# A change to a kernel

A Trainium2 kernel in raw Bass. Each change is traced through the code before it is run; then its result is given, and at the end why.

## The inputs

From the reference program:

~~~python
D_MODEL = 1024
BATCH = 1
SEQ = 512
DEPTH = 1
D_A = D_MODEL
CONV_A_WIDTH = 3
D_R = (D_MODEL * 5) // 4
N_RG_BLOCKS = 10
RG_BLOCK = D_R // N_RG_BLOCKS
CONV_R_WIDTH = 4
RG_C = 8.0
SPLITS = (D_A, 2 * D_A, 3 * D_A, 3 * D_A + D_R, 3 * D_A + 2 * D_R, 3 * D_A + 2 * D_R + D_MODEL)
D_IN = 3 * D_A + 2 * D_R + 2 * D_MODEL
N_EXPERTS = 16
N_GROUPS = 4
EXPERTS_PER_GROUP = N_EXPERTS // N_GROUPS
TOP_K = 2
D_FF_EXPERT = D_MODEL // 2
DN_ALPHA = (2.0 * DEPTH) ** 0.25
DN_BETA = (8.0 * DEPTH) ** -0.25
LN_EPS = 1e-5
kernel_name = 'hybrid_conv_rglru_grouped_moe_deepnorm'
_drawn_inputs = setup_inputs
def setup_inputs(seed: int = 0) -> dict:
    key = jax.random.key(seed)
    ks = jax.random.split(key, 24)
    def nrm(k, shape, scale):
        return jax.random.normal(k, shape, jnp.float32) * scale
    u = jax.random.uniform(ks[10], (DEPTH, D_R), jnp.float32, minval=0.9, maxval=0.999)
    p = u ** (1.0 / RG_C)
    rg_lambda = jnp.log(p) - jnp.log1p(-p)
    return {
        'x': nrm(ks[0], (BATCH, SEQ, D_MODEL), 1.0),
        'w_in': nrm(ks[1], (DEPTH, D_MODEL, D_IN), D_MODEL ** -0.5),
        'conv_a_w': nrm(ks[2], (DEPTH, CONV_A_WIDTH, D_A), CONV_A_WIDTH ** -0.5),
        'w_branch_a': nrm(ks[3], (DEPTH, D_A, D_MODEL), DN_BETA * D_A ** -0.5),
        'conv_r_w': nrm(ks[4], (DEPTH, CONV_R_WIDTH, D_R), CONV_R_WIDTH ** -0.5),
        'conv_r_b': nrm(ks[5], (DEPTH, D_R), 0.01),
        'w_rg_a': nrm(ks[6], (DEPTH, N_RG_BLOCKS, RG_BLOCK, RG_BLOCK), RG_BLOCK ** -0.5),
        'b_rg_a': nrm(ks[7], (DEPTH, N_RG_BLOCKS, RG_BLOCK), 0.01),
        'w_rg_x': nrm(ks[8], (DEPTH, N_RG_BLOCKS, RG_BLOCK, RG_BLOCK), RG_BLOCK ** -0.5),
        'b_rg_x': nrm(ks[9], (DEPTH, N_RG_BLOCKS, RG_BLOCK), 0.01),
        'rg_lambda': rg_lambda,
        'w_branch_r': nrm(ks[11], (DEPTH, D_R, D_MODEL), DN_BETA * D_R ** -0.5),
        'w_out': nrm(ks[12], (DEPTH, D_MODEL, D_MODEL), DN_BETA * D_MODEL ** -0.5),
        'ln1_g': 1.0 + nrm(ks[13], (DEPTH, D_MODEL), 0.02),
        'ln1_b': nrm(ks[14], (DEPTH, D_MODEL), 0.02),
        'w_router': nrm(ks[15], (D_MODEL, N_EXPERTS), D_MODEL ** -0.5),
        'b_router': nrm(ks[16], (N_EXPERTS,), 0.01),
        'w_exp_gate': nrm(ks[17], (DEPTH, N_EXPERTS, D_MODEL, D_FF_EXPERT), D_MODEL ** -0.5),
        'w_exp_up': nrm(ks[18], (DEPTH, N_EXPERTS, D_MODEL, D_FF_EXPERT), D_MODEL ** -0.5),
        'w_exp_down': nrm(ks[19], (DEPTH, N_EXPERTS, D_FF_EXPERT, D_MODEL), DN_BETA * D_FF_EXPERT ** -0.5),
        'ln2_g': 1.0 + nrm(ks[20], (DEPTH, D_MODEL), 0.02),
        'ln2_b': nrm(ks[21], (DEPTH, D_MODEL), 0.02),
    }
def setup_inputs(seed=0):
    import zlib
    import numpy as np
    out = dict(_drawn_inputs(seed))
    spreads = {}
    factors = {'b_rg_a': 84.043, 'b_rg_x': 32.393, 'ln2_g': 25.722, 'ln2_b': 23.947, 'conv_r_b': 2.717}
    for name, (base, spread) in spreads.items():
        noise = np.random.default_rng([zlib.crc32(name.encode()), seed]).standard_normal(out[name].shape)
        drawn = base * np.exp(spread * noise) if base else spread * noise
        out[name] = __import__('jax').numpy.asarray(drawn.astype(out[name].dtype))
    for name, factor in factors.items():
        out[name] = (out[name] * factor).astype(out[name].dtype)
    return out
~~~

## The kernel

This version passes the check below. Parts that the changes do not touch are left out, as marked.

~~~python
from contextlib import ExitStack
import concourse.bass as bass
from concourse import mybir
P = 128
F32 = mybir.dt.float32
F32R = mybir.dt.float32r
BF16 = mybir.dt.bfloat16
I32 = mybir.dt.int32
U32 = mybir.dt.uint32
ACT = mybir.ActivationFunctionType
ALU = mybir.AluOpType
AX = mybir.AxisListType.X
# ... lines 13 to 19 left out
        self.eng, self.sem, self.n = eng, sem, 0
    def link(self, ins):
        ins.then_inc(self.sem, 1)
        self.n = self.n + 1
        self.eng.wait_ge(self.sem, self.n)
# ... lines 25 to 30 left out
def trunk_moe(nc, x, w_in, conv_a_w, w_branch_a, conv_r_w, conv_r_b, w_rg_a, b_rg_a, w_rg_x, b_rg_x,
              rg_lambda, w_branch_r, w_out, ln1_g, ln1_b, w_router, b_router,
              w_exp_gate, w_exp_up, w_exp_down, ln2_g, ln2_b, out):
    _, S, D = x.shape
    DR = conv_r_b.shape[1]
    NE, DF = w_exp_gate.shape[1], w_exp_gate.shape[3]
    GRP = 4
    NG = NE // GRP
    KD, KR, KF = D // P, DR // P, DF // P
    TT = S // P
    ALPHA = 2.0 ** 0.25
    BLOCKS = NE + (2 * S - 1) // (P + 1)
    ROWS = 2 * S
    assert (S, D, DR, NE, DF) == (512, 1024, 1280, 16, 512)
    COL_H, COL_B, COL_C = 0, D, 2 * D
# ... lines 46 to 55 left out
    HALVES = 2
    SH = S // HALVES
    CHUNKS = HALVES * KD // 2
# ... lines 59 to 64 left out
    x1d = nc.dram_tensor("x1d", (ROWS + P, D), F32, kind="Internal").ap()
    ys = nc.dram_tensor("ys", (ROWS + P, D), F32, kind="Internal").ap()
    tab = nc.dram_tensor("tab", (BLOCKS * P, 2), I32, kind="Internal").ap()
    with ExitStack() as ctx:
        base = (nc.sbuf_base + 31) // 32 * 32
        def at(name, kib, shape, dt=F32):
            return nc.alloc_sbuf_tensor_at(name, shape, dt, offset=base + int(kib * KIB))
        def sem(name):
            return ctx.enter_context(nc.semaphore(name))
# ... lines 74 to 86 left out
        rows = at("rows", 102, [P, P])
# ... lines 88 to 100 left out
        x1 = at("x1", 186, [P, TT, D])
        ident = at("ident", 202, [P, P])
        before = at("before", 202.5, [P, P])
        ones = at("ones", 203, [P, P])
        chan = at("chan", 203.5, [P, P])
        wr = at("wr", 204, [P, KD, NE])
        decay = at("decay", 204.5, [P, 8, KR])
        brow = at("brow", 204.875, [P, NE])
        iota_e = at("iota_e", 204.9375, [P, NE])
# ... lines 110 to 113 left out
        slots = at("slots", 206.25, [P, P], BF16)
# ... lines 115 to 117 left out
        plan = at("plan", 205.25, [P, 8], I32)
        pick0 = at("pick0", 204.84375, [P, 4], U32)
        cur = at("cur", 205.28125, [P, 2], I32)
        keys = at("keys", 205.3125, [P, 3, TT])
        tokid = at("tokid", 205.375, [P, TT, 2], BF16)
# ... lines 123 to 128 left out
        chosen = at("chosen", 155.75, [P, 2, TT, NE])
# ... lines 130 to 160 stand in the diff
        small_landed = sem("small_landed")
        masks = sem("masks")
# ... lines 163 to 208 left out
        o_l = sem("o_l")
        o_done = sem("o_done")
        ln1_landed = sem("ln1_landed")
# ... lines 212 to 217 stand in the diff
        logit_done = sem("logit_done")
# ... lines 219 to 223 left out
        plan_done = sem("plan_done")
# ... lines 225 to 231 stand in the diff
        scat = sem("scat")
        lists_landed = sem("lists_landed")
        cur_landed = sem("cur_landed")
        dve_step = sem("dve_step")
# ... lines 236 to 240 left out
        d_lo = sem("d_lo")
# ... lines 242 to 247 stand in the diff
        silu_done = sem("silu_done")
        h_done = sem("h_done")
        h_t = sem("h_t")
        h_h = sem("h_h")
        h_l = sem("h_l")
# ... lines 253 to 260 left out
        C_CA = lambda k, j: k * KD + j
# ... lines 262 to 268 stand in the diff
                if s < 4:
                    sp.wait_ge(gu_lo, b * 4 + (s - 3))
                else:
                    sp.wait_ge(d_lo, b * 2 + (s - 5))
            if expert is not None:
                sp.wait_ge(gu_lo, 4 * NE)
            e = b if expert is None else expert
            w = (w_exp_gate, w_exp_up, w_exp_down)[s // 2]
            w = w[0, e] if isinstance(e, int) else w[0, ds(e, 1)].rearrange("a k n -> (a k) n")
            if s < 4:
                src = w.rearrange("(k p) n -> p k n", p=P)[:, 4 * (s % 2):4 * (s % 2) + 4, :]
            else:
                src = w.rearrange("(k p) n -> p k n", p=P)[:, :, (s - 4) * DF:(s - 3) * DF]
            sp.dma_start(est[s][:], src).then_inc(e_landed[s], 16)
        @block.sync
        def _(sp):
# ... lines 285 to 309 left out
            for src, n in ((conv_a_w[0].rearrange("k (j c) -> (k j) c", c=P), 3 * KD),
# ... lines 311 to 317 stand in the diff
            load_rg(1, 1)
            sp.dma_start(wr[:], w_router.rearrange("(k p) e -> p k e", p=P)).then_inc(small_landed, 16)
            sp.dma_start(brow[:], b_router.rearrange("(a e) -> a e", a=1).to_broadcast([P, NE])
                         ).then_inc(small_landed, 16)
# ... lines 322 to 351 left out
            for s in range(2):
                load_expert(sp, 0, s)
# ... lines 354 to 372 stand in the diff
            with sp.Fori(3, NE) as b:
# ... lines 374 to 399 left out
        def _(pool):
# ... lines 401 to 419 left out
            nc.gpsimd.iota(tokid[:, :, 1], pattern=[[P, TT]], base=0, channel_multiplier=0,
                           allow_small_or_imprecise_dtypes=True).then_inc(masks, 1)
            nc.gpsimd.iota(vacant[:, :, 0], pattern=[[1, P]], base=ROWS,
                           channel_multiplier=0).then_inc(masks, 1)
            nc.gpsimd.memset(vacant[:, :, 1], 0).then_inc(masks, 1)
            pool.wait_ge(masks, 10)
            pool.wait_ge(tile_done, 20)
            pool.dma_start(tab.rearrange("(b p) w -> b p w", p=P), vacant[0:BLOCKS]).then_inc(tab_cleared, 16)
# ... lines 428 to 459 stand in the diff
                if b >= 4:
# ... lines 461 to 463 left out
            pool.wait_ge(plan_done, 2)
# ... lines 465 to 481 left out
        def _(pe):
# ... lines 483 to 508 left out
            pe.wait_ge(xt_lo, 2)
# ... lines 510 to 516 stand in the diff
                for k in range(K):
# ... lines 518 to 521 left out
                    mm = pe.matmul(bank, s_lo[:, k, :], m_hi[:, k, :], start=False, stop=(k == K - 1))
# ... lines 523 to 563 left out
            for N0, bank, moving, read, K in (
# ... lines 565 to 569 left out
                if N0 == N_GA:
# ... lines 571 to 576 stand in the diff
                n = KR if N0 == N_YR else KD
# ... lines 578 to 581 left out
                with pe.Fori(1, n // 2) as i:
# ... lines 583 to 589 stand in the diff
                for k in range(KD):
                    if t == 0:
                        if h == 0:
# ... lines 593 to 642 stand in the diff
                for q in range(t):
# ... lines 644 to 646 left out
            for q in range(TT):
                mm = pe.matmul(psB[1][:, TT * NE:(TT + 1) * NE], ones_b[:], sel[:, q, :],
                               start=(q == 0), stop=(q == TT - 1))
            mm.then_inc(pos_done, 1)
            def rows_t(b, p, landed, count):
                pe.wait_ge(landed, count)
                if not (isinstance(b, int) and b == 0):
                    pe.wait_ge(xe_l, b)
                for k in range(KD):
# ... lines 656 to 672 stand in the diff
                pe.wait_ge(h_done, b + 1)
                if not first:
                    pe.wait_ge(h_l, b)
                for k in range(KF):
                    mm = pe.transpose(psC[1][:, 0, k * P:(k + 1) * P], hb[:, k * P:(k + 1) * P], ident[:])
                mm.then_inc(h_t, 1)
            def down(b, first=False):
                pe.wait_ge(h_l, b + 1)
                for s in range(2):
# ... lines 682 to 684 left out
                    for k in range(KF):
                        pe.matmul(psB[s], hT_hi[:, k, :], ehi[4 + s][:, k, :], start=(k == 0), stop=False)
                        pe.matmul(psB[s], hT_hi[:, k, :], elo[4 + s][:, k, :], start=False, stop=False)
# ... lines 688 to 708 stand in the diff
                gate_up(b)
                rows_t(b + 1, p, landed, count)
                down(b - 1)
# ... lines 712 to 718 stand in the diff
            hidden_t(NE - 1)
            down(NE - 1)
            pe.wait_ge(plan_done, 2)
# ... lines 722 to 742 left out
        def _(act):
# ... lines 744 to 805 left out
            with act.Fori(0, KD // 2) as i:
                for q in range(2):
                    j, m = 2 * i + q, 3 * q
                    N = lambda n: (6 * i + (N_A + m + n), 3 * i + (N_A + m + n) // 2)
# ... lines 810 to 878 left out
            def e_round(b, s, first=False):
                act.wait_ge(e_landed[s], b * 16 + 16)
                if not first:
                    if s < 4:
                        act.wait_ge(gu_used, b * 4 + (s - 3))
                    else:
# ... lines 885 to 893 stand in the diff
            o_round(4)
# ... lines 895 to 897 left out
            e_round(0, 1, first=True)
# ... lines 899 to 924 stand in the diff
                    act.wait_ge(h_done, b)
                A(sg[:], psA[0], ACT.Silu).then_inc(silu_done, 1)
            def hidden_round(b, first=False):
                act.wait_ge(h_t, b + 1)
                if not first:
                    act.wait_ge(d_used, b * 2)
                A(hT_hi[:], psC[1][:, 0, :].rearrange("p (k c) -> p k c", c=P), ACT.Copy).then_inc(h_h, 1)
            def y_out(b, s):
                act.wait_ge(d_used, b * 2 + (s + 1))
                if b < 2:
                    act.wait_ge(lists_landed, 16)
                else:
# ... lines 937 to 957 stand in the diff
            y_out(NE - 2, 0)
# ... lines 959 to 963 left out
            act.wait_ge(plan_done, 2)
# ... lines 965 to 983 left out
        def _(dve):
# ... lines 985 to 1066 left out
            def gated_conv(i):
                for q in range(2):
                    j, m = 2 * i + q, 3 * q
                    N = 6 * i + (N_A + m)
# ... lines 1071 to 1089 left out
            def branch_a(i):
                for p in range(2):
                    lo(2 * i + (N_BA + p + 2), p)
                    if p == 0:
                        dve.wait_ge(sq_done, i + 1)
                        q = ds(i * QC, QC)
                        chain.link(V.scalar_tensor_tensor(tf[:, q], zf[:, q], 1.0, tf[:, q], ALU.add, ALU.mult))
# ... lines 1097 to 1102 stand in the diff
                    chain.link(V.tensor_tensor_scan(_tile(zbuf, j), _tile(zbuf, j), _tile(ibuf, j), 0.0,
# ... lines 1104 to 1107 left out
                    V.scalar_tensor_tensor(tmp[1][:], tmp[5][:], 1.0 / GELU_A, yr[p][:],
                                           ALU.add, ALU.mult).then_inc(y_q, 1)
# ... lines 1110 to 1126 left out
            def gr(i, last):
                for p in range(2):
                    lo(2 * i + (N_GR + p + 2), p, K=KR if last else KD)
# ... lines 1130 to 1135 stand in the diff
                h, q = c // (KD // 2), c % (KD // 2)
                dve.wait_ge(o_h, c + 1)
                V.tensor_tensor(o_lo[h][:, 2 * q:2 * q + 2, :], o_st[c % 3][:], o_hi[h][:, 2 * q:2 * q + 2, :],
                                ALU.subtract).then_inc(o_l, 1)
# ... lines 1140 to 1150 left out
            def e_rest(b, s):
                if s < 4:
                    dve.wait_ge(gu_hi, b * 4 + (s + 1))
                else:
                    dve.wait_ge(d_hi, b * 2 + (s - 3))
                V.tensor_tensor(elo[s][:], est[s][:], ehi[s][:], ALU.subtract).then_inc(gu_lo if s < 4 else d_lo, 1)
# ... lines 1157 to 1163 stand in the diff
                chain.link(V.bn_aggr(st1[:, t, 12:14], st1[:, t, 0:12].rearrange("p (a c) -> p a c", c=6)))
                V.tensor_scalar(st1[:, t, 14:15], st1[:, t, 13:14], LN_EPS, 0.25, ALU.add, ALU.mult).then_inc(var_done, 1)
                dve.wait_ge(std_done, t + 1)
                chain.link(V.reciprocal(st1[:, t, 16:17], st1[:, t, 15:16]))
# ... lines 1168 to 1177 stand in the diff
            def variance(u, n, count, eps=LN_EPS):
                dve.wait_ge(stats_done, count)
                for v in range(u, u + n):
                    ins = V.bn_aggr(stat[:, 24 + 2 * v:26 + 2 * v],
                                    stat[:, 12 * v:12 * v + 12].rearrange("p (a c) -> p a c", c=6))
                chain.link(ins)
                for v in range(u, u + n):
                    ins = V.tensor_scalar(stat[:, 28 + v:29 + v], stat[:, 25 + 2 * v:26 + 2 * v], eps, 0.25,
# ... lines 1186 to 1211 left out
            dve.wait_ge(ln1_landed, 32)
# ... lines 1213 to 1220 stand in the diff
                chain.link(V.tensor_tensor(o, a, b, op))
            def red(o, a, op):
                chain.link(V.tensor_reduce(o, a, AX, op))
            ex, iota3 = r16[1], iota_e[:].unsqueeze(1).to_broadcast([P, TT, NE])
            lb, inside = r16[2], r16[4]
            def beats(o, v):
                o = o[:].rearrange("p g (a b) -> p g a b", b=4)
                for d, mine, other in ((1, o[:, :, 0:3, 0], o[:, :, 0:3, 3]),
# ... lines 1229 to 1231 left out
                    ins = V.tensor_tensor(other, v[:, :, d:4], v[:, :, 0:4 - d], ALU.is_gt)
# ... lines 1233 to 1241 stand in the diff
            red(r16[3][:].rearrange("p t e -> p (t e)"), won_e[:].rearrange("p g (e c) -> p (g e) c", c=3), ALU.add)
# ... lines 1243 to 1251 left out
            dve.wait_ge(sel_done, 1)
# ... lines 1253 to 1258 stand in the diff
            at_pos = psB[1][:, 0:TT * NE].rearrange("p (t e) -> p t e", e=NE)
# ... lines 1260 to 1281 stand in the diff
            chain.link(V.tensor_tensor_scan(inc, ones[:, 0:NE], ext, 0.0, ALU.mult, ALU.add))
# ... lines 1283 to 1290 left out
            V.tensor_reduce(rowsum[:, 0, :], row[:], AX, ALU.max)
# ... lines 1292 to 1297 stand in the diff
            tt(paid[0][:], r16[8][:], r16[3][:], ALU.mult)
# ... lines 1299 to 1303 left out
            dve.wait_ge(masks, 6)
            for n in range(2):
# ... lines 1306 to 1319 stand in the diff
                V.tensor_tensor(xe_lo[:], psC[0][:].rearrange("p a (k c) -> p (a k) c", c=P), xe_hi[:],
                                ALU.subtract).then_inc(xe_l, 1)
            def hidden(b, first=False):
                dve.wait_ge(silu_done, b + 1)
                dve.wait_ge(gu_used, b * 4 + 4)
                if not first:
                    dve.wait_ge(h_t, b)
                V.tensor_tensor(hb[:], sg[:], psA[1], ALU.mult).then_inc(h_done, 1)
            def hidden_rest(b):
# ... lines 1329 to 1351 stand in the diff
            hidden_rest(NE - 1)
            e_rest(NE - 1, 5)
            dve.wait_ge(plan_done, 2)
# ... lines 1355 to 1408 left out
~~~

## The check

Each version is built for the chip and then run in the instruction-level simulator with its race detector on. The run must end, and the outputs must be finite and agree with the reference within bounds. A version can fail by a data race, a semaphore race, a deadlock, NaN or inf, wrong values, a read of memory that it has not written, or a refusal by the build. The simulator fills memory that was never written with NaN and refuses most reads of bytes that still belong to an earlier tile.

## Change 1, to the kernel above

~~~diff
--- before.py
+++ after.py
@@ -130,31 +130,37 @@
         rowsum = at("rowsum", 161.75, [P, 2, TT])
         x1T = at("x1T", 170, [P, TT, KD, P])
         ln1_gb = [at("ln1_g", 92, [P, D]), at("ln1_b", 72, [P, D])]
+        wr_b = at("wr_b", 202.5, [P, KD, NE])
+        folded = at("folded", 207.3125, [P, 2, NE])
+        shift = at("shift", 207.4375, [P, TT, NE])
         o_st = [at(f"o_st{p}", 174 + 4 * p, [P, 2, S]) for p in range(3)]
         o_hi = [at(f"o_hi{h}", o, [P, KD, S], F32R) for h, o in enumerate([76, 106])]
         o_lo = [at(f"o_lo{h}", o, [P, KD, S], F32R) for h, o in enumerate([0, 122])]
         st1 = at("st1", 207, [P, TT, 20])
-        est = [at(f"est{s}", o, [P, 4, DF]) for s, o in enumerate([16, 24, 0, 8, 32, 40])]
-        ehi = [at(f"ehi{s}", o, [P, 4, DF], F32R) for s, o in enumerate([48, 64, 76, 106, 122, 170])]
-        elo = [at(f"elo{s}", o, [P, 4, DF], F32R) for s, o in enumerate([56, 96, 84, 114, 130, 178])]
+        est = [at(f"est{s}", o, [P, 4, DF]) for s, o in enumerate([16, 24, 32, 40, 106, 114])]
+        ehi = [at(f"ehi{s}", o, [P, 4, DF], F32R) for s, o in enumerate([48, 64, 76, 0, 122, 170])]
+        elo = [at(f"elo{s}", o, [P, 4, DF], F32R) for s, o in enumerate([56, 96, 84, 8, 130, 178])]
         xe = [at("xe0", 138, [P, D]), at("xe1", 92, [P, D])]
         xe_hi = at("xe_hi", 142, [P, KD, P], F32R)
         xe_lo = at("xe_lo", 146, [P, KD, P], F32R)
+        xe1_hi = at("xe1_hi", 162, [P, KD, P], F32R)
+        xe1_lo = at("xe1_lo", 166, [P, KD, P], F32R)
         sg = at("sg", 150, [P, DF])
         hb = at("hb", 152, [P, DF])
         hT_hi = at("hT_hi", 154, [P, KF, P], F32R)
         hT_lo = at("hT_lo", 156, [P, KF, P], F32R)
         yb = [at("yb0", 158, [P, D]), at("yb1", 72, [P, D])]
         ln2_gb = at("ln2_gb", 162, [P, 2, D])
-        chosen_by = at("chosen_by", 151, [P, 3, TT, P], BF16)
+        chosen_by = at("chosen_by", 152, [P, 2, TT, P], BF16)
+        first_by = at("first_by", 150, [P, TT, P])
         yg = at("yg", 0, [P, 2, TT, D])
         pairs = [ctx.enter_context(nc.psum_tensor(f"ps{n}", [P, 2, S], F32)) for n in "CDAB"]
         psC = pairs[0:2]
         psA, psB = ([pair[:, i, :] for i in range(2)] for pair in pairs[2:4])
         ps6 = [psC[0][:, 0, :], psC[0][:, 1, :], psC[1][:, 0, :], psC[1][:, 1, :], psB[0], psB[1]]
-        pick_ps = [psA[0], psA[1], psC[1][:, 0, :]]
+        logit_ps = [psB[0][:, t * NE:(t + 1) * NE] for t in range(TT - 1)] + [psB[1][:, 0:NE]]
+        pick_ps = [None, psC[1][:, 0, :], psC[1][:, 1, :]]
         out_ps = [pairs[3], pairs[0], pairs[1], pairs[2]]
-        back_ps = [pairs[0], pairs[1], pairs[0], pairs[1]]
         x_landed = [sem(f"x_landed{t}") for t in range(TT)]
         sp_step = sem("sp_step")
         rows_landed = sem("rows_landed")
@@ -212,6 +218,10 @@
         stats_done = sem("stats_done")
         var_done = sem("var_done")
         std_done = sem("std_done")
+        r_done = sem("r_done")
+        x1_half = sem("x1_half")
+        folding = sem("folding")
+        fold_t = sem("fold_t")
         x1_done = sem("x1_done")
         x1_t = sem("x1_t")
         x1T_done = sem("x1T_done")
@@ -225,7 +235,9 @@
         trash_zeroed = sem("trash_zeroed")
         tab_cleared = sem("tab_cleared")
         x1_stored = sem("x1_stored")
+        x1_again = sem("x1_again")
         key_done = sem("key_done")
+        first_done = sem("first_done")
         by_done = sem("by_done")
         pick_t = sem("pick_t")
         pick_done = sem("pick_done")
@@ -242,6 +254,9 @@
         d_used = sem("d_used")
         xe_landed = [sem(f"xe_landed{p}") for p in range(2)]
         more_landed = sem("more_landed")
+        x0_t = sem("x0_t")
+        x0_h = sem("x0_h")
+        x0_l = sem("x0_l")
         xe_t = sem("xe_t")
         xe_h = sem("xe_h")
         xe_l = sem("xe_l")
@@ -262,7 +277,9 @@
         C_CR = lambda k, j: 3 * KD + k * KR + j
         C_CB = 3 * KD + 4 * KR
         C_BA, C_BX, C_LAM = C_CB + KR, C_CB + 2 * KR, C_CB + 3 * KR
-        NROW = C_LAM + KR
+        C_G = C_LAM + KR
+        C_BN = C_G + KD
+        NROW = C_BN + KD
         block = ctx.enter_context(nc.Block())
         def load_expert(sp, b, s, expert=None, again=False):
             if again or b > 0:
@@ -311,7 +328,9 @@
                            (conv_r_w[0].rearrange("k (j c) -> (k j) c", c=P), 4 * KR),
                            (conv_r_b[0].rearrange("(j c) -> j c", c=P), KR),
                            (b_rg_a[0], KR), (b_rg_x[0], KR),
-                           (rg_lambda[0].rearrange("(j c) -> j c", c=P), KR)):
+                           (rg_lambda[0].rearrange("(j c) -> j c", c=P), KR),
+                           (ln1_g[0].rearrange("(j c) -> j c", c=P), KD),
+                           (ln1_b[0].rearrange("(j c) -> j c", c=P), KD)):
                 sp.dma_start(rows[r:r + n, :], src).then_inc(rows_landed, 16)
                 r += n
             load_rg(0, 0)
@@ -354,19 +373,23 @@
             for q, v in enumerate((ln1_g, ln1_b)):
                 sp.dma_start(ln1_gb[q][:], v.to_broadcast([P, D])).then_inc(ln1_landed, 16)
             load_out(7)
-            for s in (4, 5):
-                load_expert(sp, 0, s)
-            sp.wait_ge(o_done, TT)
             for s in (2, 3):
                 load_expert(sp, 0, s)
             for s in range(2):
                 load_expert(sp, 1, s)
-            for t in range(TT):
+            for t in range(TT - 1):
                 sp.wait_ge(x1_done, t + 1)
                 sp.dma_start(x1d[t * P:(t + 1) * P, :], x1[:, t, :]).then_inc(x1_stored, 16)
+            sp.wait_ge(o_done, HALVES * TT)
+            for s in (4, 5):
+                load_expert(sp, 0, s)
+            sp.wait_ge(x1_done, TT)
+            sp.dma_start(x1d[S - P:S, :], x1[:, TT - 1, :]).then_inc(x1_stored, 16)
+            for s in range(2, 4):
+                load_expert(sp, 1, s)
             for t in range(TT):
-                sp.dma_start(x1d[S + t * P:S + (t + 1) * P, :], x1[:, t, :]).then_inc(x1_stored, 16)
-            for s in range(2, 6):
+                sp.dma_start(x1d[S + t * P:S + (t + 1) * P, :], x1[:, t, :]).then_inc(x1_again, 16)
+            for s in range(4, 6):
                 load_expert(sp, 1, s)
             for s in range(4):
                 load_expert(sp, 2, s)
@@ -428,32 +451,29 @@
             pool.dma_start(x1d[ROWS:ROWS + P, :], zero[:]).then_inc(trash_zeroed, 16)
             pool.wait_ge(tab_cleared, 16)
             pool.wait_ge(trash_zeroed, 16)
-            def gather(b, idx):
-                pool.indirect_dma_start(out=xe[b % 2][:], out_offset=None, in_=x1d,
+            def gather(b, idx, n=ROWS):
+                pool.indirect_dma_start(out=xe[b % 2][:], out_offset=None, in_=x1d[0:n, :],
                                         in_offset=bass.IndirectOffsetOnAxis(ap=idx, axis=0),
-                                        bounds_check=ROWS - 1, oob_is_err=False).then_inc(xe_landed[b % 2], 16)
+                                        bounds_check=n - 1, oob_is_err=False).then_inc(xe_landed[b % 2], 16)
             def scatter(b, idx):
                 pool.wait_ge(y_evac, b * 2 + 2)
                 pool.indirect_dma_start(out=ys, out_offset=bass.IndirectOffsetOnAxis(ap=idx, axis=0),
                                         in_=yb[b % 2][:], in_offset=None, bounds_check=ROWS - 1,
                                         oob_is_err=False).then_inc(y_stored[b % 2] if b < NE - 1 else more_stored, 16)
-            pool.wait_ge(x1_stored, 32 * TT)
-            pool.wait_ge(pick_done, 1)
-            gather(0, pick0[:, 0:1])
-            pool.wait_ge(pick_done, 2)
-            gather(1, pick0[:, 1:2])
+            pool.wait_ge(x1_stored, 16 * TT)
+            for e in (1, 2):
+                pool.wait_ge(pick_done, e)
+                gather(e, pick0[:, e:e + 1], S)
             pool.wait_ge(dest_done, 1)
             for n in range(2):
                 for t in range(TT):
                     pool.indirect_dma_start(
                         out=tab, out_offset=bass.IndirectOffsetOnAxis(ap=dest[:, n, t:t + 1], axis=0),
                         in_=pick[:, n, t, :], in_offset=None).then_inc(scat, 16)
-            pool.wait_ge(xe_t, 1)
-            pool.wait_ge(pick_done, 3)
-            gather(2, pick0[:, 2:3])
             pool.wait_ge(scat, 16 * 2 * TT)
             pool.dma_start(lists[:], tab.rearrange("(b p) w -> p b w", p=P)).then_inc(lists_landed, 16)
             pool.wait_ge(lists_landed, 16)
+            pool.wait_ge(x1_again, 16 * TT)
             for b in range(3, NE):
                 pool.wait_ge(xe_t, b - 1)
                 gather(b, lists[:, b, 0:1].bitcast(U32))
@@ -510,7 +530,7 @@
             first_half(range(2))
             x_back(3)
             first_half(range(2, KD))
-            pe.wait_ge(rows_landed, 16 * 6)
+            pe.wait_ge(rows_landed, 16 * 8)
             pe.transpose(psB[0][:, 0:NROW], rows[0:NROW, :], ident[0:NROW, 0:NROW]).then_inc(chan_t, 1)
             def product(bank, stat, moving, K, ready=None):
                 (s_hi, s_lo), (m_hi, m_lo) = stat, moving
@@ -571,6 +591,12 @@
                     pe.wait_ge(ya_done, KD)
                 if N0 == N_GR:
                     pe.wait_ge(hg_done, KR)
+                    pe.wait_ge(folding, 1)
+                    for n in range(2):
+                        for k in range(KD):
+                            mm = pe.matmul(psC[0][:, 0, n * NE:(n + 1) * NE], ones[:], (wr, wr_b)[n][:, k, :],
+                                           start=(k == 0), stop=(k == KD - 1))
+                    mm.then_inc(fold_t, 1)
                 if N0 == N_BR:
                     pe.wait_ge(ga_read, KD)
                     pe.wait_ge(hg_l, KR)
@@ -583,7 +609,7 @@
                     for p in range(2):
                         pe.wait_ge(read, 2 * i + (p - 1))
                         tile(2 * i + (N0 + p), p, bank[p], moving, K)
-            def out_tile(h, t):
+            def out_tile(h, t, between=None):
                 if t == TT - 1:
                     pe.wait_ge(mf_done, KD)
                 cols = slice(t * P, (t + 1) * P)
@@ -593,50 +619,55 @@
                             pe.wait_ge(mg_l, k + 1)
                         if k % 2 == 0:
                             pe.wait_ge(o_l, h * KD // 2 + k // 2 + 1)
+                    if between is not None and k == KD // 2:
+                        between()
                     pe.matmul(out_ps[t][:, h, :], mg_hi[:, k, cols], o_hi[h][:, k, :], start=(k == 0), stop=False)
                     pe.matmul(out_ps[t][:, h, :], mg_lo[:, k, cols], o_hi[h][:, k, :], start=False, stop=False)
                     mm = pe.matmul(out_ps[t][:, h, :], mg_hi[:, k, cols], o_lo[h][:, k, :], start=False,
                                    stop=(k == KD - 1))
                 mm.then_inc(o_done, 1)
-            def x1_back(t):
-                pe.wait_ge(x1_done, t + 1)
-                if t < 2:
-                    pe.wait_ge(stats_done, TT + t + 2)
-                else:
-                    pe.wait_ge(x1T_done, t - 1)
-                for k in range(KD):
-                    mm = pe.transpose(back_ps[t][:, k // 4, (k % 4) * P:(k % 4 + 1) * P],
+            def r_back(t, h):
+                pe.wait_ge(r_done, h * TT + t + 1)
+                for k in range(4 * h, 4 * h + 4):
+                    mm = pe.transpose(out_ps[t][:, h, (k % 4) * P:(k % 4 + 1) * P],
                                       x1[:, t, k * P:(k + 1) * P], ident[:])
-                mm.then_inc(x1_t, 1)
+                return mm
+            def rows_back(t):
+                r_back(t, 0)
+                r_back(t, 1).then_inc(x1_t, 1)
             def warm(n, bank=psB[1]):
                 for _ in range(n):
                     pe.matmul(bank, ehi[0][:, 0, 0:P], ehi[0][:, 0, :], start=True, stop=True)
+            def router_part(t, ks):
+                for k in ks:
+                    mm = pe.matmul(logit_ps[t], x1T[:, t, k, :], wr[:, k, :],
+                                   start=(k == 0), stop=(k == KD - 1))
+                return mm
             def router(t):
                 pe.wait_ge(x1T_done, t + 1)
-                for k in range(KD):
-                    mm = pe.matmul(psB[0][:, t * NE:(t + 1) * NE], x1T[:, t, k, :], wr[:, k, :],
-                                   start=(k == 0), stop=(k == KD - 1))
-                mm.then_inc(logit_done, 1)
+                router_part(t, range(KD)).then_inc(logit_done, 1)
+            def between_2():
+                rows_back(1)
+                router(0)
+            def between_3():
+                rows_back(2)
+                r_back(3, 0).then_inc(x1_t, 1)
             pe.wait_ge(gr_read, KD)
-            pe.wait_ge(small_landed, 32)
             for t in range(TT):
                 out_tile(0, t)
-            for t in range(TT - 1):
-                out_tile(1, t)
-            x1_back(0)
-            out_tile(1, TT - 1)
+            out_tile(1, 0)
+            out_tile(1, 1, lambda: rows_back(0))
+            out_tile(1, 2, between_2)
+            out_tile(1, 3, between_3)
+            router(1)
+            router(2)
+            r_back(3, 1).then_inc(x1_t, 1)
+            pe.wait_ge(x1T_done, TT)
+            router_part(3, range(0, 4))
+            pe.wait_ge(x1T_done, TT + 1)
+            router_part(3, range(4, KD)).then_inc(logit_done, 1)
             pe.wait_ge(gu_hi, 1)
-            x1_back(1)
-            x1_back(2)
-            router(0)
-            router(1)
-            warm(3)
-            router(2)
-            warm(2)
-            x1_back(3)
-            warm(4)
-            router(3)
-            warm(9)
+            warm(14, psC[1][:, 1, :])
             pe.wait_ge(sel_done, 1)
             pe.wait_ge(masks, 8)
             for t in range(TT):
@@ -656,17 +687,21 @@
                     mm = pe.transpose(psC[0][:, k // 4, (k % 4) * P:(k % 4 + 1) * P],
                                       xe[p][:, k * P:(k + 1) * P], ident[:])
                 mm.then_inc(xe_t, 1)
-            def gate_up(b, first=False):
-                pe.wait_ge(xe_l, b + 1)
-                for s in range(4):
+            def gate_up(b, first=False, parts=range(4), rows=None):
+                x_hi, x_lo = rows or (xe_hi, xe_lo)
+                if not first:
+                    pe.wait_ge(xe_l, b + 1)
+                for s in parts:
+                    if first and s < 2:
+                        pe.wait_ge((x0_l, xe_l)[s], 1)
                     if s % 2 == 0 and not first:
                         pe.wait_ge((silu_done, h_done)[s // 2], b)
                     pe.wait_ge(gu_lo, b * 4 + (s + 1))
                     for k in range(4):
                         q = 4 * (s % 2) + k
-                        pe.matmul(psA[s // 2], xe_hi[:, q, :], ehi[s][:, k, :], start=(q == 0), stop=False)
-                        pe.matmul(psA[s // 2], xe_hi[:, q, :], elo[s][:, k, :], start=False, stop=False)
-                        mm = pe.matmul(psA[s // 2], xe_lo[:, q, :], ehi[s][:, k, :], start=False,
+                        pe.matmul(psA[s // 2], x_hi[:, q, :], ehi[s][:, k, :], start=(q == 0), stop=False)
+                        pe.matmul(psA[s // 2], x_hi[:, q, :], elo[s][:, k, :], start=False, stop=False)
+                        mm = pe.matmul(psA[s // 2], x_lo[:, q, :], ehi[s][:, k, :], start=False,
                                        stop=(q == KD - 1))
                     mm.then_inc(gu_used, 1)
             def hidden_t(b, first=False):
@@ -688,21 +723,37 @@
                         mm = pe.matmul(psB[s], hT_lo[:, k, :], ehi[4 + s][:, k, :], start=False,
                                        stop=(k == KF - 1))
                     mm.then_inc(d_used, 1)
-            warm(4, psB[0])
-            for e in range(3):
-                pe.wait_ge(by_done, e + 1)
+            def picks(e):
+                for q in range(TT):
+                    mm = pe.matmul(pick_ps[e][:, 0:2], chosen_by[:, e - 1, q, :], tokid[:, q, :],
+                                   start=(q == 0), stop=(q == TT - 1))
+                mm.then_inc(pick_t, 1)
+            warm(6, psB[0])
+            pe.wait_ge(x1_done, TT - 1)
+            pe.wait_ge(x1_half, 1)
+            for k in range(KD):
+                if k == 4:
+                    pe.wait_ge(x1_done, TT)
                 for t in range(TT):
-                    mm = pe.matmul(pick_ps[e][:, 0:2], chosen_by[:, e, t, :], tokid[:, t, :],
-                                   start=(t == 0), stop=(t == TT - 1))
-                mm.then_inc(pick_t, 1)
-            warm(14, psB[0])
-            rows_t(0, 0, xe_landed[0], 16)
-            warm(9, psB[0])
-            gate_up(0, first=True)
+                    if k == 0:
+                        pe.wait_ge(first_done, t + 1)
+                    mm = pe.matmul(psC[0][:, k // 4, (k % 4) * P:(k % 4 + 1) * P], x1[:, t, k * P:(k + 1) * P],
+                                   first_by[:, t, :], start=(t == 0), stop=(t == TT - 1))
+                if k == 3:
+                    mm.then_inc(x0_t, 1)
+                    pe.wait_ge(by_done, 1)
+                    picks(1)
+            mm.then_inc(xe_t, 1)
+            gate_up(0, first=True, parts=range(1))
+            pe.wait_ge(by_done, 2)
+            picks(2)
+            gate_up(0, first=True, parts=range(1, 2))
             rows_t(1, 1, xe_landed[1], 16)
+            gate_up(0, first=True, parts=range(2, 4))
+            gate_up(1, parts=range(2), rows=(xe1_hi, xe1_lo))
             hidden_t(0, first=True)
-            gate_up(1)
-            rows_t(2, 0, xe_landed[0], 32)
+            gate_up(1, parts=range(2, 4), rows=(xe1_hi, xe1_lo))
+            rows_t(2, 0, xe_landed[0], 16)
             down(0, first=True)
             hidden_t(1)
             def turn(b, p, landed, count):
@@ -712,7 +763,7 @@
                 hidden_t(b)
             with pe.Fori(1, NE // 2 - 1) as i:
                 turn(2 * i, 1, xe_landed[1], i * 16 + 16)
-                turn(2 * i + 1, 0, xe_landed[0], i * 16 + 32)
+                turn(2 * i + 1, 0, xe_landed[0], i * 16 + 16)
             turn(NE - 2, 1, xe_landed[1], NE // 2 * 16)
             gate_up(NE - 1)
             down(NE - 2)
@@ -885,9 +936,10 @@
                         act.wait_ge(d_used, b * 2 + (s - 5))
                 A(ehi[s][:], est[s][:], ACT.Copy).then_inc(gu_hi if s < 4 else d_hi, 1)
             act.wait_ge(mg_l, KD)
-            def x1_copy(t):
-                act.wait_ge(x1_t, t + 1)
-                A(x1T[:, t], back_ps[t][:].rearrange("p a (k c) -> p (a k) c", c=P), ACT.Copy).then_inc(x1T_done, 1)
+            def rT_copy(t, halves=(0, 1)):
+                lo, n = 4 * halves[0], 4 * len(halves)
+                A(x1T[:, t, lo:lo + n], out_ps[t][:, halves[0]:halves[-1] + 1, :].rearrange("p a (k c) -> p (a k) c", c=P),
+                  ACT.Copy).then_inc(x1T_done, 1)
             def std(t):
                 act.wait_ge(var_done, t + 1)
                 A(st1[:, t, 15:16], st1[:, t, 14:15], ACT.Sqrt).then_inc(std_done, 1)
@@ -899,26 +951,35 @@
             o_round(7)
             std(0)
             act.wait_ge(o_done, TT)
+            act.wait_ge(o_l, CHUNKS)
+            act.wait_ge(x1_t, 1)
+            rT_copy(0)
             e_round(0, 2, first=True)
             std(1)
-            act.wait_ge(o_l, CHUNKS)
-            x1_copy(0)
+            act.wait_ge(x1_t, 2)
+            rT_copy(1)
+            e_round(0, 3, first=True)
             std(2)
-            x1_copy(1)
+            act.wait_ge(x1_t, 3)
+            rT_copy(2)
+            act.wait_ge(x1_t, 4)
+            rT_copy(3, (0,))
+            act.wait_ge(x1_t, 5)
+            rT_copy(3, (1,))
             std(3)
-            x1_copy(2)
-            act.wait_ge(o_done, HALVES * TT)
-            e_round(0, 3, first=True)
-            x1_copy(3)
+            A(decay[:, 7, 0:1], ones[:, 0:1], ACT.Exp)
             act.wait_ge(lmax_done, 1)
             A(r16[1][:], r16[0][:], ACT.Exp).then_inc(exp_done, 1)
+            act.wait_ge(o_done, HALVES * TT)
             e_round(0, 4, first=True)
-            e_round(0, 5, first=True)
             def rows_round(b, first=False):
                 act.wait_ge(xe_t, b + 1)
                 if not first:
                     act.wait_ge(gu_used, b * 4)
                 A(xe_hi[:], psC[0][:].rearrange("p a (k c) -> p (a k) c", c=P), ACT.Copy).then_inc(xe_h, 1)
+            def rows_half(q):
+                A(xe_hi[:, 4 * q:4 * q + 4], psC[0][:, q, :].rearrange("p (k c) -> p k c", c=P), ACT.Copy
+                  ).then_inc((x0_h, xe_h)[q], 1)
             def silu(b, first=False):
                 act.wait_ge(gu_used, b * 4 + 2)
                 if not first:
@@ -937,21 +998,42 @@
                     act.wait_ge(y_stored[b % 2], b // 2 * 16)
                 A(yb[b % 2][:, s * DF:(s + 1) * DF], psB[s], ACT.Copy,
                   scale=lists[:, b, 1:2].bitcast(F32)).then_inc(y_evac, 1)
-            rows_round(0, first=True)
-            def turn(b, prev=True, first=False):
+            act.wait_ge(x0_t, 1)
+            rows_half(0)
+            act.wait_ge(xe_t, 1)
+            rows_half(1)
+            def turn(b):
                 e_round(b + 1, 0)
                 e_round(b + 1, 1)
-                silu(b, first)
+                silu(b)
                 rows_round(b + 1)
                 e_round(b + 1, 2)
                 e_round(b + 1, 3)
                 for s in range(2):
-                    if prev:
-                        e_round(b, 4 + s)
-                        y_out(b - 1, s)
-                hidden_round(b, first)
-            turn(0, prev=False, first=True)
-            for b in range(1, NE - 1):
+                    e_round(b, 4 + s)
+                    y_out(b - 1, s)
+                hidden_round(b)
+            e_round(1, 0)
+            e_round(1, 1)
+            act.wait_ge(xe_t, 2)
+            A(xe1_hi[:], psC[0][:].rearrange("p a (k c) -> p (a k) c", c=P), ACT.Copy).then_inc(xe_h, 1)
+            silu(0, first=True)
+            e_round(0, 5, first=True)
+            e_round(1, 2)
+            e_round(1, 3)
+            hidden_round(0, first=True)
+            e_round(2, 0)
+            e_round(2, 1)
+            silu(1)
+            act.wait_ge(xe_t, 3)
+            A(xe_hi[:], psC[0][:].rearrange("p a (k c) -> p (a k) c", c=P), ACT.Copy).then_inc(xe_h, 1)
+            e_round(2, 2)
+            e_round(2, 3)
+            for s in range(2):
+                e_round(1, 4 + s)
+                y_out(0, s)
+            hidden_round(1)
+            for b in range(2, NE - 1):
                 turn(b)
             silu(NE - 1)
             e_round(NE - 1, 4)
@@ -1097,6 +1179,12 @@
                         V.tensor_tensor(xf[:, q], xf[:, q], tf[:, q], ALU.mult).then_inc(bt_done, 1)
             chain.loop(KD // 2, branch_a, 1)
             dve.wait_ge(bt_done, 4)
+            dve.wait_ge(small_landed, 32)
+            dve.wait_ge(masks, 3)
+            for v, c0 in ((wr_b, C_BN), (wr, C_G)):
+                chain.link(V.tensor_tensor(v[:], wr[:],
+                                           chan[:, c0:c0 + KD].unsqueeze(2).to_broadcast([P, KD, NE]), ALU.mult))
+            dve.sem_inc(folding, 1)
             def gelu_r(i):
                 for p in range(2):
                     j = 2 * i + p
@@ -1130,6 +1218,9 @@
             with dve.Fori(0, KD // 2 - 1) as i:
                 gr(i, False)
             gr(KD // 2 - 1, True)
+            dve.wait_ge(fold_t, 1)
+            V.tensor_copy(folded[:, 0, :], psC[0][:, 0, 0:NE])
+            chain.link(V.tensor_tensor(folded[:, 1, :], psC[0][:, 0, NE:2 * NE], brow[:], ALU.add))
             dve.wait_ge(gr_read, KD)
             dve.wait_ge(m_done, KD)
             def o_rest(c):
@@ -1157,7 +1248,8 @@
             def residual(h, t):
                 row = x1[:, t, h * S:(h + 1) * S]
                 dve.wait_ge(o_done, h * TT + t + 1)
-                chain.link(V.scalar_tensor_tensor(row, row, ALPHA, out_ps[t][:, h, :], ALU.mult, ALU.add))
+                V.scalar_tensor_tensor(row, row, ALPHA, out_ps[t][:, h, :], ALU.mult, ALU.add).then_inc(r_done, 1)
+                dve.wait_ge(r_done, h * TT + t + 1)
                 V.bn_stats(st1[:, t, 6 * h:6 * h + 6], row).then_inc(stats_done, 1)
             def norm(t):
                 dve.wait_ge(stats_done, TT + t + 1)
@@ -1168,10 +1260,22 @@
                 chain.link(V.scalar_tensor_tensor(st1[:, t, 17:18], st1[:, t, 16:17], st1[:, t, 14:15], st1[:, t, 15:16],
                                                   ALU.mult, ALU.add))
                 chain.link(V.reciprocal(st1[:, t, 18:19], st1[:, t, 17:18]))
+                chain.link(V.tensor_tensor(st1[:, t, 19:20], st1[:, t, 12:13], st1[:, t, 18:19], ALU.mult))
+                chain.link(V.scalar_tensor_tensor(shift[:, t, :], folded[:, 0, :], st1[:, t, 19:20], folded[:, 1, :],
+                                                  ALU.mult, ALU.subtract))
+            def spread(t):
+                dve.wait_ge(x1_t, t + 1)
                 chain.link(V.scalar_tensor_tensor(x1[:, t, :], x1[:, t, :], st1[:, t, 12:13], ln1_gb[0][:],
                                                   ALU.subtract, ALU.mult))
                 V.scalar_tensor_tensor(x1[:, t, :], x1[:, t, :], st1[:, t, 18:19], ln1_gb[1][:],
                                        ALU.mult, ALU.add).then_inc(x1_done, 1)
+            def spread_half(t, h, done):
+                cols = slice(h * S, (h + 1) * S)
+                dve.wait_ge(x1_t, 5)
+                chain.link(V.scalar_tensor_tensor(x1[:, t, cols], x1[:, t, cols], st1[:, t, 12:13], ln1_gb[0][:, cols],
+                                                  ALU.subtract, ALU.mult))
+                V.scalar_tensor_tensor(x1[:, t, cols], x1[:, t, cols], st1[:, t, 18:19], ln1_gb[1][:, cols],
+                                       ALU.mult, ALU.add).then_inc(done, 1)
             def moments(halves, u):
                 for h, half in enumerate(halves):
                     V.bn_stats(stat[:, 12 * u + 6 * h:12 * u + 6 * h + 6], half).then_inc(stats_done, 1)
@@ -1213,8 +1317,8 @@
             for t in range(TT):
                 residual(1, t)
                 norm(t)
-            e_rest(0, 2)
-            dve.wait_ge(small_landed, 32)
+                if t < TT - 1:
+                    spread(t)
             def b16(v):
                 return v.unsqueeze(2).to_broadcast([P, TT, NE])
             def tt(o, a, b, op):
@@ -1233,9 +1337,11 @@
                 chain.link(ins)
             def fours(v):
                 return v[:].rearrange("p t (g e) -> p (t g) e", e=GRP)
-            dve.wait_ge(logit_done, TT)
-            tt(lb[:], psB[0][:, 0:TT * NE].rearrange("p (t e) -> p t e", e=NE),
-               brow[:].unsqueeze(1).to_broadcast([P, TT, NE]), ALU.add)
+            for t in range(TT):
+                dve.wait_ge(logit_done, max(t + 1, TT - 1))
+                ins = V.scalar_tensor_tensor(lb[:, t, :], logit_ps[t], st1[:, t, 18:19],
+                                             shift[:, t, :], ALU.mult, ALU.subtract)
+            chain.link(ins)
             red(r1[0][:], lb[:], ALU.max)
             V.tensor_tensor(r16[0][:], lb[:], b16(r1[0][:]), ALU.subtract).then_inc(lmax_done, 1)
             beats(won_e, fours(lb))
@@ -1253,6 +1359,7 @@
             for e in range(3):
                 ins = V.tensor_scalar(keys[:, e, :], sel[:, :, e], -1000.0, 1000.0, ALU.mult, ALU.add)
             chain.link(ins)
+            spread_half(TT - 1, 0, x1_half)
             dve.wait_ge(pos_done, 1)
             cnt, ext, inc, bb = (r16[n][:, 0, :] for n in (9, 10, 11, 12))
             pos, row = r16[13], r16[14]
@@ -1260,22 +1367,23 @@
             def listed(e):
                 dve.wait_ge(key_done, e + 1)
                 for t in range(TT):
-                    ins = V.tensor_scalar(chosen_by[:, e, t, :], slots[:], keys[:, e, t:t + 1], None, ALU.is_equal)
+                    ins = V.tensor_scalar(chosen_by[:, e - 1, t, :], slots[:], keys[:, e, t:t + 1], None, ALU.is_equal)
                 ins.then_inc(by_done, 1)
             def picked(e):
-                dve.wait_ge(pick_t, e + 1)
+                dve.wait_ge(pick_t, e)
                 V.tensor_scalar(pick0[:, e:e + 1], pick_ps[e][:, 0:1], pick_ps[e][:, 1:2],
                                 None, ALU.add).then_inc(pick_done, 1)
             for e in range(3):
                 V.tensor_tensor(keys[:, e, :], keys[:, e, :], at_pos[:, :, e], ALU.add).then_inc(key_done, 1)
-            listed(0)
+            dve.wait_ge(key_done, 1)
+            for t in range(TT):
+                V.tensor_scalar(first_by[:, t, :], slots[:], keys[:, 0, t:t + 1], None, ALU.is_equal
+                                ).then_inc(first_done, 1)
+            spread_half(TT - 1, 1, x1_done)
             listed(1)
-            picked(0)
             listed(2)
             V.tensor_copy(pos[:], at_pos)
             chain.link(V.tensor_copy(cnt, psB[1][:, TT * NE:(TT + 1) * NE]))
-            picked(1)
-            picked(2)
             chain.link(V.tensor_scalar(ext, cnt, float(P), None, ALU.is_gt))
             for n in range(2, TT):
                 chain.link(V.scalar_tensor_tensor(ext, cnt, float(n * P), ext, ALU.is_gt, ALU.add))
@@ -1292,6 +1400,14 @@
             red(r1[1][:], row[:], ALU.add)
             chain.link(V.tensor_tensor(rowsum[:, 1, :], r1[1][:], rowsum[:, 0, :], ALU.subtract))
             chain.link(V.tensor_scalar(dest[:], rowsum[:], -1.0, None, ALU.add))
+            picked(1)
+            def rows_half(q):
+                dve.wait_ge((x0_h, xe_h)[q], 1)
+                V.tensor_tensor(xe_lo[:, 4 * q:4 * q + 4], psC[0][:, q, :].rearrange("p (k c) -> p k c", c=P),
+                                xe_hi[:, 4 * q:4 * q + 4], ALU.subtract).then_inc((x0_l, xe_l)[q], 1)
+            rows_half(0)
+            rows_half(1)
+            picked(2)
             paid = [r16[6], r16[7]]
             tt(r16[8][:], ex[:], sel[:], ALU.mult)
             tt(r16[3][:], row[:], b16(rowsum[:, 0, :]), ALU.is_equal)
@@ -1306,14 +1422,7 @@
                 ins = V.scalar_tensor_tensor(pick[:, n, :, 1].bitcast(F32), r1[5 + n][:], 1.0 / ALPHA, r1[8][:],
                                              ALU.mult, ALU.mult)
             ins.then_inc(dest_done, 1)
-            more_n = BLOCKS - NE
-            below, owner = chosen[:].rearrange("p a t e -> p (a t) e")[:, 0:more_n], rowsum[:].rearrange("p a t -> p (a t)")[:, 0:more_n]
-            tt(below, inc.unsqueeze(1).to_broadcast([P, more_n, NE]),
-               iota_e[:, 0:more_n].unsqueeze(2).to_broadcast([P, more_n, NE]), ALU.is_le)
-            red(owner, below, ALU.add)
-            chain.link(V.tensor_scalar(owner, owner, float(NE - 1), None, ALU.min))
-            chain.link(V.tensor_copy(plan[:, 0:more_n], owner))
-            V.tensor_copy(plan[:, 7:8], inc[:, NE - 1:NE]).then_inc(plan_done, 2)
+            e_rest(0, 2)
             e_rest(0, 3)
             def rows_rest(b):
                 dve.wait_ge(xe_h, b + 1)
@@ -1329,23 +1438,45 @@
                 dve.wait_ge(h_h, b + 1)
                 V.tensor_tensor(hT_lo[:], psC[1][:, 0, :].rearrange("p (k c) -> p k c", c=P), hT_hi[:],
                                 ALU.subtract).then_inc(h_l, 1)
-            rows_rest(0)
-            def turn(b, prev=True, first=False):
+            def turn(b):
                 e_rest(b + 1, 0)
                 e_rest(b + 1, 1)
-                if first:
-                    e_rest(b, 4)
-                    e_rest(b, 5)
-                hidden(b, first)
+                hidden(b)
                 rows_rest(b + 1)
                 e_rest(b + 1, 2)
                 e_rest(b + 1, 3)
-                if prev:
-                    e_rest(b, 4)
-                    e_rest(b, 5)
+                e_rest(b, 4)
+                e_rest(b, 5)
                 hidden_rest(b)
-            turn(0, prev=False, first=True)
-            with dve.Fori(1, NE - 1) as b:
+            e_rest(1, 0)
+            dve.wait_ge(xe_h, 2)
+            V.tensor_tensor(xe1_lo[:], psC[0][:].rearrange("p a (k c) -> p (a k) c", c=P), xe1_hi[:],
+                            ALU.subtract).then_inc(xe_l, 1)
+            e_rest(1, 1)
+            hidden(0, first=True)
+            e_rest(0, 4)
+            e_rest(1, 2)
+            e_rest(1, 3)
+            hidden_rest(0)
+            e_rest(0, 5)
+            more_n = BLOCKS - NE
+            below, owner = chosen[:].rearrange("p a t e -> p (a t) e")[:, 0:more_n], rowsum[:].rearrange("p a t -> p (a t)")[:, 0:more_n]
+            tt(below, inc.unsqueeze(1).to_broadcast([P, more_n, NE]),
+               iota_e[:, 0:more_n].unsqueeze(2).to_broadcast([P, more_n, NE]), ALU.is_le)
+            red(owner, below, ALU.add)
+            chain.link(V.tensor_scalar(owner, owner, float(NE - 1), None, ALU.min))
+            chain.link(V.tensor_copy(plan[:, 0:more_n], owner))
+            V.tensor_copy(plan[:, 7:8], inc[:, NE - 1:NE]).then_inc(plan_done, 2)
+            e_rest(2, 0)
+            e_rest(2, 1)
+            hidden(1)
+            rows_rest(2)
+            e_rest(2, 2)
+            e_rest(2, 3)
+            e_rest(1, 4)
+            e_rest(1, 5)
+            hidden_rest(1)
+            with dve.Fori(2, NE - 1) as b:
                 turn(b)
             hidden(NE - 1)
             e_rest(NE - 1, 4)
~~~

### Trace

1. Hunks in order.
- Buffers: `wr_b` (202.5), `folded`, `shift`, `xe1_hi`/`xe1_lo` (162, 166) and `first_by` (150) are new. `est`/`ehi`/`elo` move, `chosen_by` shrinks, and `logit_ps`/`pick_ps` change banks.
- Semaphores: `r_done`, `x1_half`, `folding`, `fold_t`, `x1_again`, `first_done`, `x0_t`/`x0_h`/`x0_l` are added. `NROW` grows by 2·KD.
- SP: the expert loads are reordered around `o_done`, and the second x1 store signals `x1_again`.
- Pool: gathers of blocks 1 and 2 read `x1d[0:S]`; block 0 is no longer gathered.
- PE: `fold_t` matmuls, `r_back`, a split router, block 0 rows by matmul with `first_by`, and `gate_up` of blocks 0 and 1 split into parts.
- ACT: `rT_copy`, `rows_half`, and peeled turns 0 and 1.
- DVE: `wr` folding, `spread`, `spread_half`, a logits formula, peeled turns, and the plan code (`below`, `owner`, `plan`) moved to after `e_rest(0, 5)`.

2. Sizes. NROW = 24 + 40 + 10·4 + 16 = 120, so `rows[0:NROW]` and `ident[0:NROW, 0:NROW]` fit 128. Eight row loads match `16 * 8`. `st1` is 4·20·4 = 320 bytes, ending at 207.3125. `folded` is 128 bytes, ending at 207.4375, and `shift` is 256 bytes, ending at 207.6875. These do not overlap each other.

3. Do the moved expert buffers land on live o buffers? `o_hi[0]` is 76–92, `o_hi[1]` 106–122, `o_lo[0]` 0–16, `o_lo[1]` 122–138. `ehi2` (76) and `ehi3` (0) are written after `act.wait_ge(o_done, TT)`, when the h=0 tiles are finished. `est4`/`est5` (106, 114) are loaded after `sp.wait_ge(o_done, HALVES * TT)`, and `ehi4` (122) comes after the same wait on ACT. `est2`/`est3` now sit at 32 and 40, where the old `est4`/`est5` were loaded at the same point. `x1T` 170–186 covers `o_st` 174–186; `act.wait_ge(o_l, CHUNKS)` precedes the first `rT_copy`.

4. Does the out-projection loop cycle? Trip t=0: `norm(0)`, then `spread(0)` needs x1_t 1. PE raises that inside `out_tile(1, 1)` via `rows_back(0)`, needing r_done 5, which `residual(1,0)` gives. Trip t=1: x1_t 2 comes from `rows_back(1)` at r_done 6. Trip t=2: x1_t 3 comes from `rows_back(2)` at r_done 7; `r_back(3,0)` needs only r_done 4. `router(0)` in `between_2` needs x1T_done 1, from `rT_copy(0)`, after `std(0)`, which needs var_done 1 from inside `norm(0)`. No cycle. Logits 0–2 go to psB[0], which is `out_ps[0]`; `router(0)` waits for the copy of both of its banks, and the residuals precede `r_back` through `r_done`.

5. x1 in place: `spread` overwrites `x1[:, t]` while PE may read it; `dve.wait_ge(x1_t, t + 1)` and, for t=3, `x1_t` 5 cover that. `x1_done` ends at 4: three spreads plus `spread_half(TT - 1, 1, x1_done)`. The block 0 matmuls wait for x1_done 3, x1_half 1, each `first_done`, and x1_done 4 at k=4.

6. Peeled blocks, deadlock question. PE `gate_up(0)` s=0 needs x0_l 1 and gu_lo 1. `picks(2)` then gives pick_t 2, so DVE `picked(2)`, which follows both `rows_half` calls, proceeds. PE `rows_t(1)` needs xe_l 1 and the gather. `gate_up(0)` s=2,3 needs gu_lo 3, 4 from `e_rest(0, 2)`, `e_rest(0, 3)`. ACT e_round(1,0) and (1,1) need gu_used 1, 2. `gate_up(1)` first half needs xe_l 2, silu_done 1 and gu_lo 6, from `e_rest(1, 1)`, which precedes `hidden(0)`. Then come `hidden_t(0)`, `hidden_round(0)` and `hidden_rest(0)`. It runs through.

7. The moved plan block. Its write is `tt(below, ...)`, with `below` = `chosen[...][:, 0:more_n]` and `chosen = at("chosen", 155.75, [P, 2, TT, NE])`, unchanged. more_n = BLOCKS − NE = 1023 // 129 = 7, so the write is 7·16·4 = 448 bytes: 155.75 to 156.1875 KiB. What else lives there? `hT_hi = at("hT_hi", 154, [P, KF, P], F32R)` is 4·128·4 = 2048 bytes: 154–156. `hT_lo` is 156–158. So `below` covers the last 256 bytes of `hT_hi` (k=3, columns 64–127) and the first 192 bytes of `hT_lo` (k=0, columns 0–47).

8. When is `hT` live? ACT `hidden_round(0, first=True)` writes `hT_hi` and increments h_h to 1. DVE `hidden_rest(0)` writes `hT_lo` and increments h_l to 1. PE `down(0, first=True)` waits `pe.wait_ge(h_l, b + 1)` and reads `hT_hi[:, k, :]` and `hT_lo[:, k, :]` for s = 0 and 1. In the new DVE order: `hidden_rest(0)`, `e_rest(0, 5)`, `tt(below, ...)`. Before the change the block ran ahead of `rows_rest(0)`, hence before any hT write.

9. Does a wait keep `below` behind `down(0)`? DVE's last waits before it are h_h 1 (`hidden_rest`) and d_hi 2 (`e_rest(0, 5)`). d_hi 2 comes from ACT `e_round(0, 5, first=True)`, which with first skips the `d_used` wait and stands before `hidden_round(0)`. DVE does not wait on d_used at all before `below`. The `chain` waits count only DVE's own increments. PE also runs `gate_up(1)` s=2,3 and `rows_t(2)` between `hidden_t(0)` and `down(0)`, so the reads come late. The d_lo wait inside `down` is in left-out lines; with or without it no edge goes from PE's reads to DVE's write. Engines meet only through semaphores, per the Trainium skill's architecture overview. A write and reads of the same SBUF bytes are therefore unordered.

10. A second overlap: `owner` is `rowsum` at 161.75, inside `yb0` (158–162). `y_out(0, 1)` writes columns 512–1023 of `yb0`, at 160–162, after d_used 2 and `lists_landed`. DVE's `red(owner, ...)` has no order with it. This is less certain in time, but the same kind. The home of `inc` (`r16[11]`) is in left-out lines.

11. Remaining places. `xe1_hi`/`xe1_lo` share 162–170 with `ln2_gb`, whose load is left out. `wr_b` covers `before`, whose last reader is left out; `wr_b` is written after `dve.wait_ge(masks, 3)`. `sg` (150) and `hb` (152) overwrite `first_by` and `chosen_by` only after gu_used, which PE raises after reading `first_by`; `hidden(0)` waits gu_used 4, after `picks(2)`.

12. Weighing: no cycle or earlier failure appears in the printed lines. The moved `below` write strikes `hT_hi`/`hT_lo` of block 0 while `down(0)` has no ordering against it. The race detector should report this first; unchecked, it would also corrupt block 0's values. The forecast is a data race.

Verdict before the run: it fails with a data race (chance of passing: 4 in 100).

### Result

The version failed with a data race.

~~~text
RaceCondition: Single-core race (core 0)
READ(r16_11_119) without proper synchronization with prior op WRITE(hT_lo_198) which is DVE instruction #466, but this READ is only synchronized with DVE instructions through #462.
Prior Instruction I-5408 : DVE TensorTensor wait:S[h_h]>=1 out=[dt.float32r@hT_lo_198_set:[[512, 128], [1, 512]]] in=[dt.float32@psD_set:[[1024, 128], [1, 512]], dt.float32r@hT_hi_197_set:[[512, 128], [1, 512]]] op=AluOpType.subtract  update:S[h_l]++1
Current Instruction I-5411 : DVE TensorTensor out=[dt.float32@chosen_155_set:[[128, 128], [1, 112]]] in=[dt.float32@r16_11_119_set:[[64, 128], [0, 7], [1, 16]], dt.float32@iota_e_94_set:[[16, 128], [1, 7], [0, 16]]] op=AluOpType.is_le  update:S[dve_step]++1
~~~

## Trying a fix

Steps 7 to 9 found the misplaced plan block, though they expected its write against `down(0)` to be reported. The message names its read: I-5411 `is_le` reads `inc`, `r16_11_119`, whose home step 10 left open; I-5408 of `hidden_rest(0)` wrote `hT_lo_198` over those bytes. A repair must finish the block before `hidden(0)`.

~~~diff
--- before.py
+++ after.py
@@ -1454,10 +1454,4 @@
                             ALU.subtract).then_inc(xe_l, 1)
             e_rest(1, 1)
-            hidden(0, first=True)
-            e_rest(0, 4)
-            e_rest(1, 2)
-            e_rest(1, 3)
-            hidden_rest(0)
-            e_rest(0, 5)
             more_n = BLOCKS - NE
             below, owner = chosen[:].rearrange("p a t e -> p (a t) e")[:, 0:more_n], rowsum[:].rearrange("p a t -> p (a t)")[:, 0:more_n]
@@ -1468,4 +1462,10 @@
             chain.link(V.tensor_copy(plan[:, 0:more_n], owner))
             V.tensor_copy(plan[:, 7:8], inc[:, NE - 1:NE]).then_inc(plan_done, 2)
+            hidden(0, first=True)
+            e_rest(0, 4)
+            e_rest(1, 2)
+            e_rest(1, 3)
+            hidden_rest(0)
+            e_rest(0, 5)
             e_rest(2, 0)
             e_rest(2, 1)
~~~

With the block ahead of `hidden(0)`, its accesses precede h_done 1, and through `hidden_t(0)` and h_t 1 also the write of `hT_hi`, then h_h 1, `hT_lo` and `yb0`. `inc` keeps its value, and the block waits only on DVE's own chain, so no cycle arises. The remaining risk is a later fault that the early stop hid, above all the left-out load of `ln2_gb` over `xe1_hi` and `xe1_lo`. The printed counts of the peeled blocks agree, which favours a pass. Chance of passing: 85 in 100.

The patched version passed the check.

The run confirms that the order of the block in the patched version passes the check; it was not run on a chip. The load of `ln2_gb` stands in left-out lines, so its order against `xe1_hi` and `xe1_lo` rests on the check alone. The patch cures the fault and gives up only the plan block's place behind `hidden_rest(0)` and `e_rest(0, 5)`. "A repair must finish the block before `hidden(0)`" is too strong: bytes apart for `inc`, `below` and `owner` would serve too.

## Why change 1 failed

The rule that decides the case comes from the kernel's own layout: a buffer's last read must precede the next owner's write. A wait before `tt(below, ...)` would only make the read of `hT_lo` data orderly, since `inc` is already lost by then.

Before the change the plan block stood ahead of `rows_rest(0)`, so DVE's program order and chain waits kept it ahead of `hidden(0)`, and h_done 1, h_t 1 and h_h 1 kept it ahead of both `hT` writes. A chip would be harmed too, since `plan` would be computed from overwritten `inc` (not run).

The trace in hindsight. Right forecast, and the right move of the plan block into `hT` space, but another pair than the one reported. Steps 7 to 9 decided it, and a recount of the bytes in step 7 agrees.

Step 12 is false in "The race detector should report this first": the message names DVE's own `hT_lo` write against the read of `r16_11`, not `below` against PE's `down(0)`. Step 9 looked only at PE's reads and missed that DVE pair. Step 10 left `inc` open because its address is left out; the message settles that it overlaps `hT_lo`. Step 10's second fault, `owner` in `yb0`, is gone in the patched version, which runs `owner` before `hidden(0)`.

To carry over. When a block of code is moved later past a stage that reuses memory, compare the bytes of its inputs and scratch with every buffer written in between, on the same engine too, since a wait cannot bring back an overwritten input.
